# A change to a kernel

A Trainium2 kernel in raw Bass. Each change is traced through the code before it is run; then its result is given, and at the end why.

## The inputs

From the reference program:

~~~python
D_MODEL = 1024
BATCH = 1
SEQ = 2048
DEPTH = 2
GRID_W = 64
CTX_LEN = 256
HEAD_DIM = 64
N_Q_HEADS = 12
N_KV_HEADS = 4
Q_PER_KV = N_Q_HEADS // N_KV_HEADS
ATTN_W = N_Q_HEADS * HEAD_DIM
KV_W = N_KV_HEADS * HEAD_DIM
ROPE_THETA = 10000.0
ROPE_PAIRS = HEAD_DIM // 4
Q_BLOCK = 128
N_FGROUPS = 4
FGROUP_W = 64
FNET_W = N_FGROUPS * FGROUP_W
EVEN_MIX_W = ATTN_W + FNET_W
EVEN_IN_W = 2 * ATTN_W + 2 * KV_W + 2 * FNET_W
EVEN_SPLITS = [ATTN_W, 2 * ATTN_W, 2 * ATTN_W + KV_W, 2 * ATTN_W + 2 * KV_W, 2 * ATTN_W + 2 * KV_W + FNET_W]
MLSTM_HEADS = 4
MLSTM_HEAD_DIM = 256
MLSTM_W = MLSTM_HEADS * MLSTM_HEAD_DIM
CHUNK = 128
N_GATES = 4 * MLSTM_HEADS
ODD_IN_W = 5 * MLSTM_W + N_GATES
ODD_SPLITS = [MLSTM_W, 2 * MLSTM_W, 3 * MLSTM_W, 4 * MLSTM_W, 5 * MLSTM_W]
N_EVEN = (DEPTH + 1) // 2
N_ODD = DEPTH // 2
ALPHA = (2.0 * DEPTH) ** 0.25
BETA = (8.0 * DEPTH) ** -0.25
EPS = 1e-6
kernel_name = 'hybrid_gqa_fnet_mlstm_prefix_dit'
_drawn_inputs = setup_inputs
def setup_inputs(seed: int = 0) -> dict:
    key = jax.random.key(seed)
    ks = jax.random.split(key, 17)
    nrm = lambda k, shape, std: jax.random.normal(k, shape, jnp.float32) * std
    lin = jnp.linspace(3.0, 6.0, MLSTM_HEADS, dtype=jnp.float32)
    zer = jnp.zeros((MLSTM_HEADS,), jnp.float32)
    gate_base = jnp.concatenate([zer, lin, zer, lin])
    return {
        'x': nrm(ks[0], (BATCH, SEQ, D_MODEL), 1.0),
        'c': nrm(ks[1], (BATCH, D_MODEL), 1.0),
        'ctx': nrm(ks[2], (BATCH, CTX_LEN, D_MODEL), 1.0),
        'c_ctx': nrm(ks[3], (D_MODEL,), 1.0),
        'ada_w': nrm(ks[4], (DEPTH, D_MODEL, 3 * D_MODEL), 0.5 * D_MODEL ** -0.5),
        'ada_b': nrm(ks[5], (DEPTH, 3 * D_MODEL), 0.02),
        'post_ln_gain': 1.0 + nrm(ks[6], (DEPTH, D_MODEL), 0.02),
        'post_ln_bias': nrm(ks[7], (DEPTH, D_MODEL), 0.02),
        'even_w_in': nrm(ks[8], (N_EVEN, D_MODEL, EVEN_IN_W), D_MODEL ** -0.5),
        'even_q_gain': 1.0 + nrm(ks[9], (N_EVEN, HEAD_DIM), 0.02),
        'even_k_gain': 1.0 + nrm(ks[10], (N_EVEN, HEAD_DIM), 0.02),
        'even_f_gain': 1.0 + nrm(ks[11], (N_EVEN, N_FGROUPS, FGROUP_W), 0.02),
        'even_w_fmix': nrm(ks[12], (N_EVEN, N_FGROUPS, FGROUP_W, FGROUP_W), FGROUP_W ** -0.5),
        'even_w_out': nrm(ks[13], (N_EVEN, EVEN_MIX_W, D_MODEL), BETA * EVEN_MIX_W ** -0.5),
        'odd_w_in': nrm(ks[14], (N_ODD, D_MODEL, ODD_IN_W), D_MODEL ** -0.5),
        'odd_gate_bias': gate_base + nrm(ks[15], (N_ODD, N_GATES), 0.1),
        'odd_w_out': nrm(ks[16], (N_ODD, MLSTM_W, D_MODEL), BETA * MLSTM_W ** -0.5),
    }
def setup_inputs(seed=0):
    import zlib
    import numpy as np
    out = dict(_drawn_inputs(seed))
    spreads = {}
    factors = {'even_q_gain': 8.0, 'even_k_gain': 8.0, 'even_f_gain': 21.807}
    for name, (base, spread) in spreads.items():
        noise = np.random.default_rng([zlib.crc32(name.encode()), seed]).standard_normal(out[name].shape)
        drawn = base * np.exp(spread * noise) if base else spread * noise
        out[name] = __import__('jax').numpy.asarray(drawn.astype(out[name].dtype))
    for name, factor in factors.items():
        out[name] = (out[name] * factor).astype(out[name].dtype)
    return out
~~~

## The kernel

This version passes the check below. Parts that the changes do not touch are left out, as marked.

~~~python
from contextlib import ExitStack
import numpy as np
import concourse.bass as bass
from concourse import mybir
F32 = mybir.dt.float32
F32R = mybir.dt.float32r
ALU = mybir.AluOpType
ACT = mybir.ActivationFunctionType
AX = mybir.AxisListType
P = 128
D = 1024
KD = D // P
SEQ, CTX = 2048, 256
T = SEQ + CTX
NT = T // P
CT = CTX // P
LT = SEQ // P
GRID_W = 64
HD = 64
NQ, NKV = 12, 4
QPK = NQ // NKV
QW, KVW, FW = NQ * HD, NKV * HD, 256
MH, MD = 4, 256
W0_COLS = 2560
W1_COLS = 5 * D
CH = 512
# ... lines 27 to 31 left out
VW = HD
class Memory:
    def __init__(self, nc):
        self.nc, self.stack, self.all, self.sems = nc, ExitStack(), ExitStack(), []
    def sb(self, name, shape, dt=F32):
        return self.stack.enter_context(self.nc.sbuf_tensor(name, shape, dt))
    def ps(self, name, shape=(P, 512)):
        return self.stack.enter_context(self.nc.psum_tensor(name, list(shape), F32))
    def sem(self, name, count=None):
        new = [self.nc.alloc_semaphore(name if count is None else f"{name}{i}") for i in range(count or 1)]
        self.sems += new
        return new[0] if count is None else new
# ... lines 44 to 46 left out
    def end(self):
        self.stack.close()
        self.stack = ExitStack()
        if self.sems:
            self.nc.all_engine_barrier()
            self.nc.clear_and_free_semaphores(self.sems)
            self.nc.all_engine_barrier()
            self.sems = []
class Steps:
    def __init__(self, eng, sem, base=0):
        self.eng, self.sem, self.base, self.n = eng, sem, base, 0
# ... lines 58 to 68 left out
        self.wbuf, self.bias = m.sb(tag + "w", [P, nbuf, KD // 2, CH]), m.sb(tag + "bias", [1, 2, CH])
        self.rows, self.grow = m.sb(tag + "rows", [P, CH]), m.sb(tag + "grow", [2, CH])
# ... lines 71 to 74 left out
        self.row_out, self.stored, self.done = m.sem(tag + "row_out"), m.sem(tag + "stored"), m.sem(tag + "done")
    def load(self, eng, i):
        l, c, h = self.pieces[i]
        if i >= self.nbuf:
            eng.wait_ge(self.mm, i - self.nbuf + 1)
        src = self.a["ada_w"][l, h * 512:(h + 1) * 512, c * CH:(c + 1) * CH]
        eng.dma_start(self.wbuf[:, i % self.nbuf], src.rearrange("(k p) n -> p k n", p=P)).then_inc(self.ld[i % self.nbuf], 16)
        if h == 0:
            n = i // 2
            if n >= 2:
                eng.wait_ge(self.mm, 2 * n - 2)
            eng.dma_start(self.bias[:, n % 2, :], self.a["ada_b"][l:l + 1, c * CH:(c + 1) * CH]).then_inc(self.b_ld[n % 2], 16)
# ... lines 87 to 117 left out
    def store(self, act, n):
        l, c = self.chunks[n]
        if self.turns[n]:
            return
        r = n - sum(self.turns[:n])
        act.wait_ge(self.row_mm, r + 1)
        act.wait_ge(self.stored, 16 * r)
        self.nc.scalar.activation(self.grow[:], self.prow[0:2, :], ACT.Copy).then_inc(self.row_out, 1)
        act.wait_ge(self.row_out, r + 1)
        act.dma_start(self.s["gates"][l, :, (c - 4) * CH:(c - 3) * CH], self.grow[:]).then_inc(self.stored, 16)
# ... lines 128 to 135 left out
    def all_stored(self, act):
        act.wait_ge(self.stored, 16 * (len(self.chunks) - sum(self.turns)))
# ... lines 138 to 192 left out
        self.gain_ld, self.ld, self.stored = m.sem("hq_gain_ld"), m.sem("hq_ld", 3), m.sem("hq_stored")
# ... lines 194 to 200 left out
    def load(self, sp, t):
        if t >= 3:
            sp.wait_ge(self.sq_done, t - 2)
            sp.wait_ge(self.px_done, t - 2)
            sp.wait_ge(self.table_done, t - 2)
        sp.dma_start(self.x[:, t % 3, 0:QW], self.s["proj0"][t * P:(t + 1) * P, 0:QW]).then_inc(self.ld[t % 3], 16)
        sp.dma_start(self.rope[:, t % 3], self.a["rope"][t * P:(t + 1) * P]).then_inc(self.ld[t % 3], 16)
    def loaded(self, eng, t):
        eng.wait_ge(self.ld[t % 3], 32 * (t // 3) + 32)
    def store(self, sp, t):
        sp.wait_ge(self.hi_done, t + 1)
        sp.wait_ge(self.lo_done, t + 1)
        pairs = self.s["q"].rearrange("(i e) (w d) n -> e w d i n", e=2, w=2)
        for e in range(2):
            for w, part in enumerate((self.hi, self.lo)):
                sp.dma_start(pairs[e, w, :, :, t * P:(t + 1) * P],
                             part[e * HD:(e + 1) * HD].rearrange("p b i n -> p (b i) n").bitcast(F32)).then_inc(self.stored, 16)
# ... lines 218 to 228 left out
    def constants(self, dve):
        self.nc.vector.memset(self.eps[:], HD * EPS).then_inc(self.const, 1)
        self.nc.vector.memset(self.power[:], -0.5).then_inc(self.const, 1)
# ... lines 232 to 249 left out
    def sums(self, dve, t):
        dve.wait_ge(self.sq_done, t + 1)
        if t >= 2:
            dve.wait_ge(self.rs_done, t - 1)
        self.nc.vector.tensor_reduce(self.ss[:, t % 2].rearrange("p (s h) -> p s h", s=3), self.sq, AX.X, ALU.add).then_inc(self.ss_done, 1)
# ... lines 255 to 284 left out
class GateRows:
    def __init__(self, nc, m, s, cols, dec, room, tp, hf):
        self.nc, self.s, self.cols, self.dec, self.tp, self.hf = nc, s, cols, dec, tp, hf
# ... lines 288 to 307 left out
        self.end = (slice(P - 1, P), slice(0, 1))
# ... lines 309 to 314 left out
    def load(self, sp):
        for d in range(2):
            for kind, row in enumerate((8 + 4 * d, 4 * d)):
                for g in range(4):
                    src = self.s["graw"][32 * g + row:32 * g + row + MH, :].rearrange("h (c n) -> (h c) n", n=P)
                    sp.dma_start(self.parts[d][kind][:, g, :], src).then_inc(self.ld, 16)
# ... lines 321 to 372 left out
    def scans(self, dve):
        V, do = self.nc.vector, self.do
        for d in range(2):
            dve.wait_ge(self.f_sum[d], 2)
            dve.wait_ge(self.i_sum[d], 2)
            step = 1 if d == 0 else -1
# ... lines 379 to 424 left out
        for sem in self.hf:
# ... lines 426 to 432 left out
    def columns(self, dve):
        V, do, cols = self.nc.vector, self.do, self.cols
# ... lines 435 to 440 left out
def projections(nc, m, a, s, keep, layer, cols=None, dec=None):
# ... lines 442 to 444 left out
    NCH = (W0_COLS, W1_COLS)[layer] // CH
    GATED = (3, 6)[layer]
    NAR = CH if L0 else CH // 2
    steps = [(c, t) for c in range(NCH) for t in range(0 if L0 or c < 4 else CT, NT)]
# ... lines 449 to 451 left out
    K, RING, NST, NACC, PIECES, NX = len(steps), 3 if L0 else 4, 3, 3, 2, 3
# ... lines 453 to 487 left out
    out_done, out_act, stored, warm_done = m.sem(tag + "out"), m.sem(tag + "out_act"), m.sem(tag + "stored", NST), m.sem(tag + "warm_d")
# ... lines 489 to 504 left out
    with nc.Block() as block:
        @block.sync
        def _(sp):
# ... lines 508 to 515 left out
            for k, (c, t) in enumerate(steps):
# ... lines 517 to 525 left out
                if turned_q[k]:
                    row, token = c * CH - C1_Q + (k - pair_of[k]) * 2 * P, (steps[pair_of[k]][1] - CT) * P
# ... lines 528 to 691 left out
        def _(dve):
# ... lines 693 to 721 left out
            def out_of_psum(k):
# ... lines 723 to 728 left out
                st = stage[:, k % NST, :]
# ... lines 730 to 836 left out
class SecondProjection:
# ... lines 838 to 842 left out
    def __init__(self, nc, m, a, s):
        self.nc, self.a, self.s, self.stack, self.rows = nc, a, s, ExitStack(), ExitStack()
# ... lines 845 to 917 left out
    def w_add(self, eng, p, i, parts=range(4)):
# ... lines 919 to 938 left out
        if p is not None and i in self.SUMS:
# ... lines 940 to 953 left out
    def constants(self, pool):
        self.nc.gpsimd.memset(self.half[:], -0.5).then_inc(self.ready, 1)
        self.nc.gpsimd.memset(self.eps[:], EPS).then_inc(self.ready, 1)
# ... lines 957 to 977 left out
def queries_and_sums(nc, m, a, s, keep, w):
    tag, NX, RING, NH, NACC, NST = "pa_", 2, 4, 4, 3, 3
    TOK, PAIRS, LAT = w.tokens, w.pairs, w.latent
# ... lines 981 to 984 left out
    sums = m.sb(tag + "sums", [P, 2, 4, P])
# ... lines 986 to 991 left out
    hi_done, lo_done, mm_done, out_done, stored = m.sem(tag + "hi"), m.sem(tag + "lo"), m.sem(tag + "mm"), m.sem(tag + "out"), m.sem(tag + "stored", NST)
# ... lines 993 to 1006 left out
    with nc.Block() as block:
        @block.sync
        def _(sp):
# ... lines 1010 to 1012 left out
            def rows(pair):
# ... lines 1014 to 1025 left out
            def query_out(k):
                pair, step = divmod(k, 4)
                sp.wait_ge(out_done, k + 1)
                row, token = step * 2 * P, (TOK[2 * pair] - CT) * P
# ... lines 1030 to 1186 left out
        def _(pe):
# ... lines 1188 to 1205 left out
            def query_step(k):
                pair, step = divmod(k, 4)
# ... lines 1208 to 1236 left out
def seven_products(nc, m, s, keep, w, cols, dec):
# ... lines 1238 to 1255 left out
    stored = m.sem(tag + "stored", 4)
# ... lines 1257 to 1269 left out
    with nc.Block() as block:
        @block.sync
        def _(sp):
            def store(kind, u):
                p, pair = UNITS[u]
                t = w.tokens[2 * pair] + kind // 2
                width = CH // 2 if gated[u] else CH
                at = w.COLUMNS[p] + kind % 2 * width
                finished(sp, kind, u)
                sp.dma_start(s["proj1"][t * P:(t + 1) * P, at:at + width], out[:, kind, 0:width]).then_inc(stored[kind], 16)
# ... lines 1280 to 1305 left out
        def _(act):
            def load(g):
                u, i = divmod(g, 7)
                if g >= NSTG:
                    act.wait_ge(lo_done, g - NSTG + 1)
                act.dma_start(stg[:, g % NSTG].rearrange("p k n -> p (k n)"), s["hsum"][UNITS[u][1], w.ROWS[i]]).then_inc(ld[g % NSTG], 16)
# ... lines 1312 to 1369 left out
        def _(pool):
# ... lines 1371 to 1373 left out
            def gate(kind, u):
# ... lines 1375 to 1377 left out
                G.tensor_tensor(o[:, Z], o[:, Z], f[:, Z], ALU.mult).then_inc(z_done[kind], 1)
                pool.wait_ge(z_done[kind], n + 1)
                G.tensor_tensor(o[:, O], o[:, Z], f[:, O], ALU.mult).then_inc(gate_done[kind], 1)
# ... lines 1381 to 1467 left out
        def _(pe):
            for j in range(N):
                u, i = divmod(j, 7)
                p = UNITS[u][0]
                if gate_step(j) == 22:
                    gr.turned(pe, keep["ident"])
# ... lines 1474 to 1483 left out
def second_projection(nc, m, a, s, keep, cols, dec, w):
    w.weights(m)
    outer, m.stack = m.stack, ExitStack()
    queries_and_sums(nc, m, a, s, keep, w)
    m.free()
    w.rows.close()
    seven_products(nc, m, s, keep, w, cols, dec)
    m.free()
    m.stack = outer
    m.end()
# ... lines 1494 to 1497 left out
def over_turns(eng, count, before, body, after=None):
# ... lines 1499 to 1506 left out
    if after:
        after()
def tile(fn, count, n, p, v, step):
    q = (p + step) % 2
# ... lines 1511 to 1516 stand in the diff
    WIDE = C_GATE - QW
    V_AT, U_AT = C_V - QW, C_U - QW
    raw = m.sb("hd_raw", [P, NR_RAW, WIDE])
    rope = m.sb("hd_rope", [P, NR_RAW, 2, 32])
# ... lines 1521 to 1524 left out
    px = m.sb("hd_px", [P, 2, NKV, HD])
    turn = m.sb("hd_turn", [P, NKV, HD])
    rot = m.sb("hd_rot", [P, 2, NKV, 2, HD])
    un = m.sb("hd_un", [P, 2, FW])
    gk, gf = m.sb("hd_gk", [P, HD]), m.sb("hd_gf", [P, FW])
    rows = m.sb("hd_rows", [P, T // 2], F32R)
    tk = [m.ps(f"hd_tk{i}") for i in range(2)]
    gain_ld, fgain_ld, ld = m.sem("hd_gain_ld"), m.sem("hd_fgain_ld"), m.sem("hd_ld", NR_RAW)
    fixed_done, g_done, gf_done, table_done = (m.sem("hd_" + x) for x in ("fixed", "g", "gf", "table_done"))
    sq_done, eps_done, rs_done = (m.sem("hd_" + x) for x in ("sq_done", "eps_done", "rs_done"))
    px_done, turn_done, rot_done, un_done = (m.sem("hd_" + x) for x in ("px_done", "turn_done", "rot_done", "un_done"))
    tk_done, khi_done, klo_done, rows_done, row_ld = (m.sem("hd_" + x) for x in ("tk_done", "khi_done", "klo_done", "rows_done", "row_ld"))
    un_stored = m.sem("hd_un_stored", 2)
# ... lines 1538 to 1543 stand in the diff
            def load(n):
                sp.dma_start(raw[:, n % NR_RAW, :], s["proj0"][n * P:(n + 1) * P, QW:C_GATE]).then_inc(ld[n % NR_RAW], 16)
                sp.dma_start(rope[:, n % NR_RAW], a["rope"][n * P:(n + 1) * P]).then_inc(ld[n % NR_RAW], 16)
            load(0)
            sp.dma_start(mod.sel[:], a["mod_sel"]).then_inc(mod.const, 16)
            sp.dma_start(mod.sil[:], s["sil"]).then_inc(mod.const, 16)
            for n in range(NR_RAW):
# ... lines 1551 to 1557 stand in the diff
                    sp.wait_ge(un_done, NU * (n + 1))
                    sp.wait_ge(table_done, n + 1)
# ... lines 1560 to 1570 stand in the diff
            def squares(n):
                act.wait_ge(ld[n % NR_RAW], 32 * (n // NR_RAW) + 32)
                if n >= 2:
                    act.wait_ge(rs_done, n - 1)
                if n:
                    act.wait_ge(sq_done, n)
                r = raw[:, n % NR_RAW, :]
                nc.scalar.activation(vres[:, n].rearrange("p h d -> p (h d)"), r[:, V_AT:U_AT], ACT.Copy)
                for i in range(NS):
                    at = i * HD if i < NKV else U_AT + (i - NKV) * HD
                    x = nc.scalar.activation(sq[:, i, :], r[:, at:at + HD], ACT.Square, accum_out=ss[:, n % 2, i:i + 1])
                x.then_inc(sq_done, 1)
            def high_part(n):
                act.wait_ge(tk_done, n + 1)
                nc.scalar.activation(kres[:, 0:NKV, n * P:(n + 1) * P], four(tk[n % 2]), ACT.Copy).then_inc(khi_done, 1)
            act.dma_start(gk[:], a["qk_gain"][:, QW:QW + HD].broadcast_to([P, HD])).then_inc(gain_ld, 16)
            act.dma_start(gf[:], a["f_gain"].broadcast_to([P, FW])).then_inc(fgain_ld, 16)
            squares(0)
            for n in range(NT):
                if n + 1 < NT:
                    squares(n + 1)
                if n:
# ... lines 1593 to 1601 stand in the diff
            def tables(n):
                pool.wait_ge(ld[n % NR_RAW], 32 * (n // NR_RAW) + 32)
                if n >= 2:
                    pool.wait_ge(px_done, n - 1)
                nc.gpsimd.tensor_tensor(table[:, n % 2].rearrange("p c (i d) -> p c i d", i=2), rope[:, n % NR_RAW].unsqueeze(2).broadcast_to([P, 2, 2, 32]),
                                        gk[:].rearrange("p (i d) -> p i d", i=2).unsqueeze(1).broadcast_to([P, 2, 2, 32]), ALU.mult).then_inc(table_done, 1)
# ... lines 1608 to 1620 left out
            pool.wait_ge(g_done, 1)
            tables(0)
            norms(0)
            for n in range(NT):
                if n + 1 < NT:
# ... lines 1626 to 1631 stand in the diff
        def _(dve):
# ... lines 1633 to 1638 stand in the diff
            def products(n):
                p = n % 2
                dve.wait_ge(table_done, n + 1)
                if n:
                    dve.wait_ge(turn_done, 2 * n)
                x = raw[:, n % NR_RAW, 0:KVW].rearrange("p (h d) -> p h d", d=HD)
                V.tensor_tensor(px[:], x.unsqueeze(1).broadcast_to([P, 2, NKV, HD]),
                                table[:, p].unsqueeze(2).broadcast_to([P, 2, NKV, HD]), ALU.mult).then_inc(px_done, 1)
# ... lines 1647 to 1652 left out
            def scaled(n):
# ... lines 1654 to 1658 left out
                V.tensor_tensor(rot[:, p], turn[:].unsqueeze(2).broadcast_to([P, NKV, 2, HD]),
                                rs[:, p, 0:NKV].unsqueeze(2).unsqueeze(3).broadcast_to([P, NKV, 2, HD]), ALU.mult).then_inc(rot_done, 1)
            def normal(n):
# ... lines 1662 to 1664 left out
                for i in range(NU):
                    V.scalar_tensor_tensor(un[:, p, i * HD:(i + 1) * HD], raw[:, n % NR_RAW, U_AT + i * HD:U_AT + (i + 1) * HD],
                                           rs[:, p, NKV + i:NKV + i + 1], gf[:, i * HD:(i + 1) * HD], ALU.mult, ALU.mult).then_inc(un_done, 1)
            def low_part(n):
                dve.wait_ge(khi_done, n + 1)
                V.tensor_tensor(kres[0:HD, NKV:2 * NKV, n * P:(n + 1) * P], four(tk[n % 2])[0:HD],
                                kres[0:HD, 0:NKV, n * P:(n + 1) * P].bitcast(F32), ALU.subtract).then_inc(klo_done, 1)
            dve.wait_ge(gain_ld, 16)
            V.tensor_scalar(gk[:], gk[:], float(HD) ** 0.5, None, ALU.mult).then_inc(g_done, 1)
# ... lines 1674 to 1676 left out
            V.tensor_scalar(gf[:], gf[:], float(HD) ** 0.5, None, ALU.mult).then_inc(gf_done, 1)
            dve.wait_ge(gf_done, 1)
            for n in range(NT):
                if n:
# ... lines 1681 to 1690 stand in the diff
            for n in range(NT):
                p = n % 2
                pe.wait_ge(rot_done, n + 1)
                if n >= 2:
                    pe.wait_ge(klo_done, n - 1)
                    pe.wait_ge(khi_done, n - 1)
# ... lines 1697 to 1708 stand in the diff
    LAT = NP > 1
    TOTAL = NKV * NB
    RING, QB = 6, 2 if LAT else TOTAL
    U = 3 if LAT else 1
# ... lines 1713 to 1719 left out
    qa, qb = m.sb(tag + "qa", [P, QB, W], F32R), m.sb(tag + "qb", [P, QB, W], F32R)
    qx = m.sb(tag + "qx", [P, QB, W], F32R) if LAT else qa
    e = m.sb(tag + "e", [P, RING, 2, W])
    mx = m.sb(tag + "mx", [P, NX])
    negm = m.sb(tag + "negm", [P, QB, nq], F32R)
    acc_d, acc_p = m.sb(tag + "acc_d", [P, 2, W]), m.sb(tag + "acc_p", [P, 2, W])
    asum, ot = m.sb(tag + "asum", [P, 2, W]), m.sb(tag + "ot", [P, 2, W])
    rden = m.sb(tag + "rden", [P, nq])
    NO = 2 if LAT else TOTAL
    o = m.sb(tag + "o", [P, NO, nq, HD])
    fold, ones = m.sb(tag + "fold", [P, P]), m.sb(tag + "ones", [P, 1])
    st = [m.ps(tag + f"st{i}", (P, 2, 512)) for i in range(2)]
    slots = [m.ps(tag + f"sx{i}") for i in range(3)]
    acc = m.ps(tag + "acc")
    fo = slots[2]
    NSX = 3 if LAT else 2
    assert not LAT or (NX + 1) % NSX == 0 and NX % NSX == 2
    fold_ld, ones_done, zero_done = m.sem(tag + "fold_ld"), m.sem(tag + "ones"), m.sem(tag + "zero")
    x_ld, q_ld, row_ld = (m.sem(tag + x, QB) for x in ("x_ld", "q_ld", "row_ld"))
    sx_mm, sx_max, negm_done = m.sem(tag + "sx_mm"), m.sem(tag + "sx_max"), m.sem(tag + "negm")
    st_mm, e_done, pv_mm = m.sem(tag + "st_mm"), m.sem(tag + "e"), m.sem(tag + "pv_mm")
    add_d, add_p, comb_done, asum_done = (m.sem(tag + x) for x in ("add_d", "add_p", "comb", "asum"))
    ot_done, fold_mm, rden_done, o_done = (m.sem(tag + x) for x in ("ot", "fold_mm", "rden", "o"))
    stored = m.sem(tag + "stored", 2)
    fixed = lambda n: isinstance(n, int)
    def over_blocks(eng, body):
# ... lines 1746 to 1750 left out
        for g in range(NKV):
# ... lines 1752 to 1760 left out
    use = lambda n, v: (v if LAT else 0)
    pair = lambda p, j: (NP * p + j) % RING
    prev_p = lambda p, back: (p - back) % 2 if LAT else p - back
    with nc.Block() as block:
        @block.sync
        def _(sp):
            sp.dma_start(fold[:], a["fold"]).then_inc(fold_ld, 16)
            def load_x(n, p):
                h = n // nb
                cols = bass.ds((q0 + (n % nb) * nq) * P, W)
                sp.dma_start(qx[:, p, :].bitcast(F32), s["q"][bass.ds(h, 1), :, cols].rearrange("h p n -> p (h n)")).then_inc(x_ld[p], 16)
            def load(n, p):
                h = n // nb
                cols = bass.ds((q0 + (n % nb) * nq) * P, W)
                sp.dma_start(qa[:, p, :].bitcast(F32), s["q"][bass.ds(h, 1), :, cols].rearrange("h p n -> p (h n)")).then_inc(q_ld[p], 16)
                sp.dma_start(qb[0:HD, p, :].bitcast(F32), s["q"][bass.ds(h, 1), 0:HD, cols].rearrange("h p n -> p (h n)")).then_inc(q_ld[p], 16)
            def row(n, p):
                sp.wait_ge(negm_done, n + 1)
                if fixed(n) and n == 0:
                    sp.wait_ge(zero_done, 1)
                for i in range(nq):
                    sp.dma_start(qb[HD:HD + 1, p, i * P:(i + 1) * P].bitcast(F32), negm[:, p, i:i + 1].bitcast(F32)).then_inc(row_ld[p], 16)
            def store(n, p):
                sp.wait_ge(o_done, n + 1)
                h = n // nb
                rows = bass.ds((q0 + (n % nb) * nq) * P, W)
                sp.dma_start(s["attn"][rows, bass.ds(h * HD, HD)].rearrange("(t p) d -> p t d", p=P), o[:, p % NO]).then_inc(stored[p % 2], 16)
            for n in range(QB):
                if LAT:
                    load_x(n, n)
                load(n, n)
            if LAT:
                row(0, 0)
            def body(g, n, p, v, nxt):
                more = LAT and not (fixed(n) and n + 2 >= TOTAL)
                if more:
                    sp.wait_ge(sx_mm, (n + 1) * NX)
# ... lines 1798 to 1802 left out
                if more:
                    sp.wait_ge(st_mm, (n + 1) * NP)
# ... lines 1805 to 1810 left out
        def _(act):
            def weights(n, p, j):
                k = n * NP + j
                act.wait_ge(st_mm, k + 1)
                if not (fixed(k) and k < RING):
                    act.wait_ge(pv_mm, k - RING + 1)
                    if not LAT:
                        act.wait_ge(asum_done, k - RING + 1)
# ... lines 1819 to 1824 left out
                nc.scalar.activation(e[:, pair(p, j), :, :], st[(NP * p + j) % 2][:, :, 0:W], ACT.Exp).then_inc(e_done, 1)
            def out(n, p):
                act.wait_ge(pv_mm, (n + 1) * NP)
                if not (fixed(n) and n < 2):
                    act.wait_ge(fold_mm, n - 1)
                nc.scalar.activation(ot[:, p % 2, :], acc[:, 0:W], ACT.Copy).then_inc(ot_done, 1)
# ... lines 1831 to 1838 left out
        def _(pool):
            nc.gpsimd.memset(ones[:], 1.0).then_inc(ones_done, 1)
            def sums(n, p):
                pool.wait_ge(e_done, n * NP + 6)
                if not (fixed(n) and n == 0):
                    pool.wait_ge(asum_done, n)
                nc.gpsimd.tensor_tensor(acc_p[:], e[:, pair(p, 2)], e[:, pair(p, 5)], ALU.add).then_inc(add_p, 1)
                for i, j in enumerate(IN_POOL[2:]):
                    pool.wait_ge(e_done, n * NP + j + 1)
# ... lines 1848 to 1853 left out
                if not (fixed(n) and n < 2):
                    pool.wait_ge(fold_mm, n - 1)
                nc.gpsimd.tensor_tensor(asum[:, p % 2, :], acc_p[:, 0, :], acc_p[:, 1, :], ALU.add).then_inc(asum_done, 1)
# ... lines 1857 to 1860 left out
            else:
                pool.wait_ge(zero_done, 1)
                for n in range(TOTAL):
                    pool.wait_ge(negm_done, n + 1)
                    for i in range(nq):
                        pool.dma_start(qb[HD:HD + 1, n, i * P:(i + 1) * P].bitcast(F32), negm[:, n, i:i + 1].bitcast(F32)).then_inc(row_ld[n], 16)
        @block.vector
        def _(dve):
# ... lines 1869 to 1875 left out
            def bias(n, p, v):
                dve.wait_ge(sx_max, (n + 1) * NX)
                if not (fixed(n) and n < QB):
                    dve.wait_ge(row_ld[p], v * (16 * nq))
                V.tensor_reduce(negm[:, p, :], mx[:].rearrange("p (s c) -> p s c", s=nq), AX.X, ALU.max, negate=True).then_inc(negm_done, 1)
# ... lines 1881 to 1889 left out
            def norm(n, p, v):
                dve.wait_ge(fold_mm, n + 1)
                V.reciprocal(rden[:], fo[:, 0:nq * (HD + 1)].rearrange("p (s d) -> p s d", s=nq)[:, :, HD]).then_inc(rden_done, 1)
                dve.wait_ge(rden_done, n + 1)
                if LAT and not (fixed(n) and n < 2):
                    dve.wait_ge(stored[p % 2], v * 16)
                V.tensor_tensor(o[:, p % NO], fo[:, 0:nq * (HD + 1)].rearrange("p (s d) -> p s d", s=nq)[:, :, 0:HD],
                                rden[:].unsqueeze(2).broadcast_to([P, nq, HD]), ALU.mult).then_inc(o_done, 1)
# ... lines 1898 to 1930 left out
        def _(pe):
            mm = nc.tensor.matmul
            def high_scores(n, p, v, g, x):
                if x == 0:
                    pe.wait_ge(x_ld[p], (v + 1) * 16) if LAT else pe.wait_ge(q_ld[p], 32)
                if not (fixed(n) and n == 0 and x < NSX):
                    pe.wait_ge(sx_max, n * NX + (min(x - 1, 0) if LAT and x < NSX else x + 1 - NSX))
                if LAT and x == 2 and not (fixed(n) and n < 3):
                    pe.wait_ge(o_done, n - 2)
                lo, width = spans[x % NS]
                i = x // NS
                mm(slots[x % NSX][:, 0:width], qx[:, p, i * P:(i + 1) * P], kres[:, g, lo:lo + width], start=True, stop=True).then_inc(sx_mm, 1)
            def scores(g, n, p, v, j):
# ... lines 1944 to 1950 left out
                for t in range(2):
                    keys = slice((2 * j + t) * P, (2 * j + t + 1) * P)
# ... lines 1953 to 1955 left out
            def values(g, n, p, j):
                pe.wait_ge(e_done, n * NP + j + 1)
                if j == 0 and not (fixed(n) and n == 0):
                    pe.wait_ge(ot_done, n)
                for t in range(2):
                    y = mm(acc[t * HD:(t + 1) * HD, 0:W], vres[:, 2 * j + t, g, :], e[:, pair(p, j), t, :], start=(j == 0), stop=(j == NP - 1))
                y.then_inc(pv_mm, 1)
            def folded(n, p):
# ... lines 1964 to 1969 left out
                for i in range(nq):
                    at, cols = i * (HD + 1), slice(i * P, (i + 1) * P)
# ... lines 1972 to 2018 left out
class OutWeights:
    def __init__(self, nc, m, layer, w, depth):
        tag = f"ow{layer}_"
        self.nc, self.w, self.tag, self.depth = nc, w, tag, depth
        self.whi, self.wlo = m.sb(tag + "whi", [P, KD, D], F32R), m.sb(tag + "wlo", [P, KD, D], F32R)
        self.wst = m.sb(tag + "wst", [P, depth, D])
    def signals(self, m):
        self.ld, self.hi, self.lo = m.sem(self.tag + "ld", self.depth), m.sem(self.tag + "hi"), m.sem(self.tag + "lo")
    def load(self, eng, k):
        if k >= self.depth:
            eng.wait_ge(self.lo, k - self.depth + 1)
        eng.dma_start(self.wst[:, k % self.depth], self.w[k * P:(k + 1) * P, :]).then_inc(self.ld[k % self.depth], 16)
# ... lines 2031 to 2036 left out
def fourier(nc, m, a, s, keep, out_weights):
    jobs = ((0, CT, "dft_ctx"), (CT, LT, "dft_lat"))
    H, Q = LT // 2, LT // 4
# ... lines 2040 to 2050 left out
    pg, py, po = m.ps("fo_pg"), [m.ps(f"fo_py{i}") for i in range(2)], [m.ps(f"fo_po{i}") for i in range(2)]
# ... lines 2052 to 2054 left out
    y_mm, y_out, back_out, o_mm, o_out, stored = m.sem("fo_y_mm"), m.sem("fo_y_out"), m.sem("fo_back_out"), m.sem("fo_o_mm"), m.sem("fo_o_out"), m.sem("fo_stored", NO)
    out_weights.signals(m)
    sums = [(0, 0, H + 1), (0, 1, H + 2)] + [(1, r, r) for r in (0, 8, 4, 2, 6, 1, 3, 5, 7)]
# ... lines 2058 to 2062 left out
    with nc.Block() as block:
        @block.sync
        def _(sp):
# ... lines 2066 to 2073 left out
            for n, (y, flip) in enumerate(outs):
# ... lines 2075 to 2077 left out
                rows = s["four"][0:CTX] if j == 0 else s["four"][CTX:T]
# ... lines 2079 to 2181 left out
        def _(pe):
# ... lines 2183 to 2203 left out
            for y, (j, r, slot) in enumerate(sums):
# ... lines 2205 to 2214 left out
                for h in range(2):
                    cols = slice(h * P, (h + 1) * P)
# ... lines 2217 to 2228 left out
def mixer_out(nc, m, a, s, keep, layer, out, out_weights, following=None):
# ... lines 2230 to 2251 left out
    nrm_done, fin_done, stored, ready, h_sum = m.sem(tag + "nrm"), m.sem(tag + "fin"), m.sem(tag + "stored", 2), m.sem(tag + "ready"), m.sem(tag + "hsum")
    acc_out = m.sem(tag + "acc_out")
    first = lambda n: isinstance(n, int) and n == 0
    with nc.Block() as block:
        @block.sync
        def _(sp):
            def constants():
                for i in range(2 if L0 else 1):
                    sp.dma_start(gate[:, i, :], s["gates"][layer, i:i + 1, :].broadcast_to([P, D])).then_inc(const, 16)
                sp.dma_start(gain[:], a["post_gain"][layer:layer + 1].broadcast_to([P, D])).then_inc(const, 16)
                sp.dma_start(beta[:], a["post_bias"][layer:layer + 1].broadcast_to([P, D])).then_inc(const, 16)
            def inputs(n, p, v):
                sp.wait_ge(y_done[p], v)
                rows = bass.ds((n + t0) * P, P)
# ... lines 2266 to 2305 left out
        def _(pool):
# ... lines 2307 to 2309 left out
            def post(n, p, v):
# ... lines 2311 to 2318 left out
                rows = out[bass.ds(n * P, P), :]
# ... lines 2320 to 2338 left out
        def _(dve):
            K = 3
            def sums(n, p, v):
# ... lines 2342 to 2356 left out
            def norm(n, p, v):
                c = Steps(dve, chain, n * K + 2)
                dve.wait_ge(rstd_done, n + 1)
                c.did(nc.vector.tensor_scalar(r[:], r[:], mv[:, 0:1], rstd[:], ALU.subtract, ALU.mult))
                c.wait()
                dve.wait_ge(stored[p], 16 * v)
                nc.vector.tensor_tensor(fin[:, p, :], r[:], gain[:], ALU.mult).then_inc(nrm_done, 1)
                assert c.n + 2 == K
# ... lines 2365 to 2413 left out
def mlstm(nc, m, a, s, keep, cols, dec, out_weights):
# ... lines 2415 to 2434 left out
    dw_done, sw_done, in_mm, st_mm, up_mm, vw_done = (m.sem("ml_" + x) for x in ("dw_d", "sw_d", "in", "st", "up", "vw_d"))
    inter_done, total_done, den_done, h_done, up_done = (m.sem("ml_" + x) for x in ("inter_d", "total_d", "den_d", "h_d", "up_d"))
    zeroed = m.sem("ml_zeroed")
    stored = [m.sem(f"ml_stored{i}") for i in range(RING)]
# ... lines 2439 to 2444 left out
    before = [sum(fresh[:u]) for u in range(NU + 1)]
    bank = lambda u: 0 if u <= NU // 2 else u % 2
# ... lines 2447 to 2449 left out
    with nc.Block() as block:
        @block.sync
        def _(sp):
            sp.dma_start(mask[:], a["mask"].rearrange("d p n -> p d n")).then_inc(const, 16)
            sp.wait_ge(ready, 2)
            def load(d, p, c, latent):
                rows = slice(c * P, (c + 1) * P)
                sp.dma_start(kb[:, d, p, :], s["proj1"][rows, C1_K:C1_K + D]).then_inc(ld[d][p], 16)
                if latent:
                    tokens = slice((c - CT) * P, (c - CT + 1) * P)
                    sp.dma_start(qt[:, d, p], s["qt"][:, tokens].rearrange("(k p) n -> p k n", p=P)).then_inc(ld[d][p], 16)
                    sp.dma_start(bound[:, d, p], s["mrow"][d * MH:(d + 1) * MH, rows].unsqueeze(0).broadcast_to([P, MH, P])).then_inc(ld[d][p], 16)
                sp.dma_start(vb[:, d, p, :, 0:MD], s["proj1"][rows, C1_V:C1_V + D].rearrange("p (h n) -> p h n", n=MD)).then_inc(ld[d][p], 16)
# ... lines 2463 to 2472 left out
        def _(pool):
# ... lines 2474 to 2484 left out
            def store(g):
                v, p, d = groups[g]
                pool.wait_ge(h_done, (g + 1) * MH)
                rows = chunk(v, p, d) - CT
                pool.dma_start(s["h"][d, rows * P:(rows + 1) * P, :], h[:, g % RING, :]).then_inc(stored[g % RING], 16)
# ... lines 2490 to 2597 left out
        def _(pe):
# ... lines 2599 to 2618 left out
            def scores(u):
                v, p, d, hh, c = units[u]
                if not fresh[u]:
                    return
                pe.wait_ge(tr_out, u + 1)
                if before[u] >= 2:
                    pe.wait_ge(sc_out, before[u] - 1)
                for k in range(2):
                    x = mm(psc[u % 2][:, 0:P], kt[:, u % 3, k, :], qt[:, d, p, 2 * hh + k, :], start=(k == 0), stop=(k == 1))
                x.then_inc(sc_mm, 1)
            def outputs(u):
# ... lines 2630 to 2642 left out
                x.then_inc(st_mm, 1)
# ... lines 2644 to 2646 left out
            for u in range(NU):
                if u + 1 < NU:
                    turned(u + 1)
                scores(u)
# ... lines 2651 to 2655 left out
def laid_out(x, c, ctx, c_ctx, ada_w, ada_b, post_ln_gain, post_ln_bias, even_w_in, even_q_gain, even_k_gain,
# ... lines 2657 to 2659 left out
    a["c_cols"] = np.stack([c[0].reshape(KD, P).T, c_ctx.reshape(KD, P).T], -1)
# ... lines 2661 to 2666 left out
    a["qk_gain"] = np.concatenate([even_q_gain] * NQ + [even_k_gain] * NKV, 1)
# ... lines 2668 to 2681 left out
    for kind, row in ((0, 0), (1, 8), (2, 4), (3, 12)):
        wg[:, row:row + MH] = w[:, 5 * D + kind * MH:5 * D + (kind + 1) * MH]
        gb[row:row + MH, 0] = odd_gate_bias[0, kind * MH:(kind + 1) * MH]
    a["w_gate"], a["gate_bias"] = wg, gb
    return {n: np.ascontiguousarray(np.asarray(v)) for n, v in a.items()}
def tables():
    t = {"ident": np.eye(P)}
    t["mod_sel"] = np.concatenate([np.tile(np.eye(32)[:, 0:2], (4, 1)), np.eye(P)[:, 0:1] * (np.arange(32) < 2)], 1)
    t["fold"] = np.concatenate([np.concatenate([np.eye(HD)] * 2), np.zeros((P, P - HD))], 1)
# ... lines 2691 to 2694 left out
    rope = np.zeros((T, 2, 32))
# ... lines 2696 to 2709 left out
def program(nc, a, out):
    m = Memory(nc)
    dram = lambda name, shape: nc.dram_tensor(name, list(shape), F32, kind="Internal").ap()
    s = {
        "gates": dram("s_gates", (2, 2, D)),
        "sil": dram("s_sil", (P, KD, 32)),
        "proj0": dram("s_proj0", (T, W0_COLS)),
        "un": dram("s_un", (T, FW)),
        "q": dram("s_q", (NQ, P, T)),
        "attn": dram("s_attn", (T, QW)),
        "four": dram("s_four", (T, FW)),
        "x1": dram("s_x1", (T, D)),
        "hsum": dram("s_hsum", (NT // 2, 7, P, CH)),
        "proj1": dram("s_proj1", (T, 4 * D)),
        "qt": dram("s_qt", (D, SEQ)),
        "graw": dram("s_graw", (P, T)),
        "mrow": dram("s_mrow", (2 * MH, T)),
# ... lines 2727 to 2729 left out
    keep = {}
    for name, shape in (("mod", [P, 2, 2, NT, KD]), ("ident", [P, P])):
        keep[name] = m.all.enter_context(nc.sbuf_tensor("keep_" + name, shape, F32))
    modulation(nc, m, a, s, keep)
    projections(nc, m, a, s, keep, 0)
    kres, vres = m.sb("kres", [P, 2 * NKV, T], F32R), m.sb("vres", [P, NT, NKV, VW])
# ... lines 2736 to 2743 stand in the diff
    out_weights = OutWeights(nc, m, 0, a["w_out0"], 2)
    weights_stack, m.stack = m.stack, ExitStack()
    fourier(nc, m, a, s, keep, out_weights)
    m.end()
    second = SecondProjection(nc, m, a, s)
    mixer_out(nc, m, a, s, keep, 0, s["x1"], out_weights, second)
    weights_stack.close()
    cols, dec = m.sb("cols", [P, 2, 4, MH, NT]), m.sb("dec", [P, 2 * MH * NT])
    scan_stack, m.stack = m.stack, ExitStack()
    second_projection(nc, m, a, s, keep, cols, dec, second)
    out_weights = OutWeights(nc, m, 1, a["w_out1"], 1)
    weights_stack, m.stack = m.stack, ExitStack()
    mlstm(nc, m, a, s, keep, cols, dec, out_weights)
    m.end()
    mixer_out(nc, m, a, s, keep, 1, out[0], out_weights)
# ... lines 2759 to 2772 left out
~~~

## The check

Each version is built for the chip and then run in the instruction-level simulator with its race detector on. The run must end, and the outputs must be finite and agree with the reference within bounds. A version can fail by a data race, a semaphore race, a deadlock, NaN or inf, wrong values, a read of memory that it has not written, or a refusal by the build. The simulator fills memory that was never written with NaN and refuses most reads of bytes that still belong to an earlier tile. The race detector takes semaphore waits and drains, with what follows from them, as order. Queue order serves between TensorE's matmuls and transposes, except in the row-tile case below; on another engine it does not order a compute instruction's write after an earlier compute instruction's read, whatever the distance. It also counts as data races, when nothing orders them, two engines on one PSUM bank and 32-partition quadrant, reads included; two matmuls from different row tiles of one tiling mode into one bank and quadrant; and two Pool instructions in which different Q7 cores both read or both write the same 16 partitions, the cores being counted from each operand's start partition. A wait on an engine's compute instruction covers its earlier compute instructions. Most reads of SBUF or PSUM bytes last written under another tensor's name are refused, padding included.

## Change 1, to the kernel above

~~~diff
--- before.py
+++ after.py
@@ -1511,6 +1511,105 @@
     w = v + (p + step - q) // 2
     if not isinstance(n, int) or 0 <= n + step < count:
         fn(n + step, q, w)
+class ContextAttention:
+    def __init__(self, nc, m, a, s, kres, vres):
+        self.nc, self.a, self.s, self.kres, self.vres = nc, a, s, kres, vres
+        self.W = W = CT * P
+        self.qa, self.qb = m.sb("ca_qa", [P, NQ, W], F32R), m.sb("ca_qb", [P, NQ, W], F32R)
+        self.negm = m.sb("ca_negm", [P, NQ, CT], F32R)
+        self.e, self.asum, self.ot = m.sb("ca_e", [P, 2, CT, W]), m.sb("ca_asum", [P, 2, W]), m.sb("ca_ot", [P, 2, W])
+        self.rden, self.o = m.sb("ca_rden", [P, 2, CT]), m.sb("ca_o", [P, NQ, CT, HD])
+        self.fold, self.ones = m.sb("ca_fold", [P, P]), m.sb("ca_ones", [P, 1])
+        self.sx, self.st, self.res = m.ps("ca_sx", (P, CT, W)), m.ps("ca_st", (P, CT, W)), m.ps("ca_res")
+        self.fo = self.sx[:, 0, 0:CT * (HD + 1)].rearrange("p (s d) -> p s d", s=CT)
+        self.q_ld, self.fold_ld, self.row_ld, self.stored = m.sem("ca_q_ld", NKV), m.sem("ca_fold_ld"), m.sem("ca_row_ld", NQ), m.sem("ca_stored")
+        self.fixed, self.sx_mm, self.negm_done, self.st_mm, self.e_done = (m.sem("ca_" + x) for x in ("fixed", "sx_mm", "negm", "st_mm", "e"))
+        self.pv_mm, self.asum_done, self.ot_done, self.fold_mm = (m.sem("ca_" + x) for x in ("pv_mm", "asum", "ot", "fold_mm"))
+        self.rden_done, self.o_done = m.sem("ca_rden"), m.sem("ca_o_done")
+    def load(self, sp, g):
+        mine = slice(QPK * g, QPK * (g + 1))
+        if g == 0:
+            sp.dma_start(self.fold[:], self.a["fold"]).then_inc(self.fold_ld, 16)
+        sp.dma_start(self.qa[:, mine, :].bitcast(F32), self.s["q"][mine, :, 0:self.W].rearrange("h p n -> p h n")).then_inc(self.q_ld[g], 16)
+        sp.dma_start(self.qb[0:HD, mine, :].bitcast(F32), self.s["q"][mine, 0:HD, 0:self.W].rearrange("h p n -> p h n")).then_inc(self.q_ld[g], 16)
+    def constants(self, dve):
+        self.nc.vector.memset(self.qb[HD:P].bitcast(F32), 0.0).then_inc(self.fixed, 1)
+        self.nc.vector.memset(self.ones[:], 1.0).then_inc(self.fixed, 1)
+    def high_scores(self, pe, n):
+        pe.wait_ge(self.q_ld[n // QPK], 32)
+        if n:
+            pe.wait_ge(self.negm_done, n)
+        if n >= 5:
+            pe.wait_ge(self.o_done, n - 4)
+        for i in range(CT):
+            x = self.nc.tensor.matmul(self.sx[:, i, :], self.qa[:, n, i * P:(i + 1) * P], self.kres[:, n // QPK, 0:self.W], start=True, stop=True)
+        x.then_inc(self.sx_mm, 1)
+    def bias(self, dve, n):
+        dve.wait_ge(self.sx_mm, n + 1)
+        self.nc.vector.tensor_reduce(self.negm[:, n, :], self.sx[:], AX.X, ALU.max, negate=True).then_inc(self.negm_done, 1)
+    def row(self, pool, n):
+        pool.wait_ge(self.negm_done, n + 1)
+        if n == 0:
+            pool.wait_ge(self.fixed, 1)
+        for i in range(CT):
+            pool.dma_start(self.qb[HD:HD + 1, n, i * P:(i + 1) * P].bitcast(F32), self.negm[:, n, i:i + 1].bitcast(F32)).then_inc(self.row_ld[n], 16)
+    def scores(self, pe, n):
+        g = n // QPK
+        pe.wait_ge(self.row_ld[n], 16 * CT)
+        if n:
+            pe.wait_ge(self.e_done, n)
+        for t in range(CT):
+            keys = slice(t * P, (t + 1) * P)
+            self.nc.tensor.matmul(self.st[:, t, :], self.kres[:, g, keys], self.qa[:, n, :], start=True, stop=False)
+            x = self.nc.tensor.matmul(self.st[:, t, :], self.kres[:, NKV + g, keys], self.qb[:, n, :], start=False, stop=True)
+        x.then_inc(self.st_mm, 1)
+    def exponentials(self, act, n):
+        act.wait_ge(self.st_mm, n + 1)
+        if n >= 2:
+            act.wait_ge(self.pv_mm, n - 1)
+            act.wait_ge(self.asum_done, n - 1)
+        self.nc.scalar.activation(self.e[:, n % 2], self.st[:], ACT.Exp).then_inc(self.e_done, 1)
+    def values(self, pe, n):
+        pe.wait_ge(self.e_done, n + 1)
+        if n:
+            pe.wait_ge(self.ot_done, n)
+        for t in range(CT):
+            x = self.nc.tensor.matmul(self.res[t * HD:(t + 1) * HD, 0:self.W], self.vres[:, t, n // QPK, :], self.e[:, n % 2, t, :], start=True, stop=True)
+        x.then_inc(self.pv_mm, 1)
+    def sums(self, dve, n):
+        dve.wait_ge(self.e_done, n + 1)
+        if n >= 2:
+            dve.wait_ge(self.fold_mm, n - 1)
+        self.nc.vector.tensor_tensor(self.asum[:, n % 2, :], self.e[:, n % 2, 0, :], self.e[:, n % 2, 1, :], ALU.add).then_inc(self.asum_done, 1)
+    def out(self, act, n):
+        act.wait_ge(self.pv_mm, n + 1)
+        if n >= 2:
+            act.wait_ge(self.fold_mm, n - 1)
+        self.nc.scalar.activation(self.ot[:, n % 2, :], self.res[:, 0:self.W], ACT.Copy).then_inc(self.ot_done, 1)
+    def folded(self, pe, n):
+        if n == 0:
+            pe.wait_ge(self.fold_ld, 16)
+            pe.wait_ge(self.fixed, 2)
+        else:
+            pe.wait_ge(self.o_done, n)
+        pe.wait_ge(self.negm_done, min(n + 5, NQ))
+        pe.wait_ge(self.ot_done, n + 1)
+        pe.wait_ge(self.asum_done, n + 1)
+        for i in range(CT):
+            cols = slice(i * P, (i + 1) * P)
+            self.nc.tensor.matmul(self.fo[:, i, 0:HD], self.ot[:, n % 2, cols], self.fold[:, 0:HD], start=True, stop=True)
+            x = self.nc.tensor.matmul(self.fo[:, i, HD:HD + 1], self.asum[:, n % 2, cols], self.ones[:], start=True, stop=True)
+        x.then_inc(self.fold_mm, 1)
+    def norm(self, dve, n):
+        dve.wait_ge(self.fold_mm, n + 1)
+        self.nc.vector.reciprocal(self.rden[:, n % 2, :], self.fo[:, :, HD]).then_inc(self.rden_done, 1)
+        dve.wait_ge(self.rden_done, n + 1)
+        self.nc.vector.tensor_tensor(self.o[:, n], self.fo[:, :, 0:HD], self.rden[:, n % 2, :].unsqueeze(2).broadcast_to([P, CT, HD]), ALU.mult).then_inc(self.o_done, 1)
+    def store(self, pool, n):
+        pool.wait_ge(self.o_done, n + 1)
+        pool.dma_start(self.s["attn"][0:self.W, n * HD:(n + 1) * HD].rearrange("(t p) d -> p t d", p=P), self.o[:, n]).then_inc(self.stored, 16)
+    def all_stored(self, pool):
+        pool.wait_ge(self.stored, 16 * NQ)
 def heads(nc, m, a, s, keep, kres, vres):
     NU, NR_RAW = FW // HD, 4
     NS = NKV + NU
@@ -1538,6 +1637,12 @@
     mod = Modulation(nc, m, "hm_", a, s, [(0, 4), (0, 5)] + [(1, c) for c in range(6)], 4, 1)
     PIECES = len(mod.pieces)
     four = lambda t: t[:].rearrange("p (h n) -> p h n", n=P)
+    ca = ContextAttention(nc, m, a, s, kres, vres)
+    END = NQ + 7
+    def blocks(eng, n, *steps):
+        for step, lag in steps:
+            if 0 <= n - lag < NQ:
+                step(eng, n - lag)
     with nc.Block() as block:
         @block.sync
         def _(sp):
@@ -1551,7 +1656,15 @@
                 if n:
                     load(n)
                 mod.load(sp, n)
+            ca.load(sp, 0)
             for n in range(NT):
+                if 0 < n < NKV:
+                    ca.load(sp, n)
+                if n == 3:
+                    sp.wait_ge(rows_done, 2)
+                    for h in range(NKV):
+                        for i in range(2):
+                            sp.dma_start(kres[HD:P, NKV + h, i * (T // 2):(i + 1) * (T // 2)].bitcast(F32), rows[0:HD].bitcast(F32)).then_inc(row_ld, 16)
                 if n + NR_RAW < NT:
                     sp.wait_ge(sq_done, n + 1)
                     sp.wait_ge(px_done, n + 1)
@@ -1560,11 +1673,6 @@
                     load(n + NR_RAW)
                 if n + NR_RAW < PIECES:
                     mod.load(sp, n + NR_RAW)
-                if n == 4:
-                    sp.wait_ge(rows_done, 2)
-                    for h in range(NKV):
-                        for i in range(2):
-                            sp.dma_start(kres[HD:P, NKV + h, i * (T // 2):(i + 1) * (T // 2)].bitcast(F32), rows[0:HD].bitcast(F32)).then_inc(row_ld, 16)
             sp.wait_ge(row_ld, 32 * NKV)
         @block.scalar
         def _(act):
@@ -1593,9 +1701,12 @@
                     high_part(n - 1)
                 if n >= 2 and n % 2 == 0:
                     mod.collect(act, n // 2 - 1)
+                blocks(act, n, (ca.exponentials, 5), (ca.out, 6))
                 if n >= 3 and n % 2:
                     mod.store(act, n // 2 - 1)
             high_part(NT - 1)
+            for n in range(NT, END):
+                blocks(act, n, (ca.exponentials, 5), (ca.out, 6))
             mod.all_stored(act)
         @block.gpsimd
         def _(pool):
@@ -1626,6 +1737,10 @@
                     tables(n + 1)
                     norms(n + 1)
                 store_un(n)
+                blocks(pool, n, (ca.row, 3), (ca.store, 8))
+            for n in range(NT, END + 1):
+                blocks(pool, n, (ca.row, 3), (ca.store, 8))
+            ca.all_stored(pool)
             for p in range(2):
                 pool.wait_ge(un_stored[p], 16 * (NT // 2))
         @block.vector
@@ -1633,6 +1748,7 @@
             V = nc.vector
             V.memset(eps[:], HD * EPS).then_inc(fixed_done, 1)
             V.memset(half[:], -0.5).then_inc(fixed_done, 1)
+            ca.constants(dve)
             V.memset(rows[:].bitcast(F32), 0.0).then_inc(rows_done, 1)
             dve.wait_ge(rows_done, 1)
             V.memset(rows[0:1].bitcast(F32), 1.0).then_inc(rows_done, 1)
@@ -1681,10 +1797,15 @@
                     products(n)
                     turned(n)
                 scaled(n)
+                blocks(dve, n, (ca.bias, 3))
                 normal(n)
+                blocks(dve, n, (ca.norm, 7))
                 if n:
                     low_part(n - 1)
+                blocks(dve, n, (ca.sums, 6))
             low_part(NT - 1)
+            for n in range(NT, END):
+                blocks(dve, n, (ca.norm, 7), (ca.sums, 6))
             mod.spread(dve, keep, 1)
         @block.tensor
         def _(pe):
@@ -1697,12 +1818,20 @@
                 for i in range(NKV):
                     tr = nc.tensor.transpose(four(tk[p])[:, i, :], rot[:, p, i].rearrange("p e d -> p (e d)"), keep["ident"][:])
                 tr.then_inc(tk_done, 1)
+                if n == 5:
+                    pe.wait_ge(row_ld, 32 * NKV)
+                blocks(pe, n, (ca.folded, 7), (ca.scores, 5), (ca.values, 6))
                 if n == 0:
                     pe.wait_ge(mod.const, 32)
                 if n < PIECES:
                     mod.products(pe, n)
                 if n >= 2 and n % 2 == 0:
                     mod.fold(pe, n // 2 - 1)
+                if n == 2:
+                    pe.wait_ge(khi_done, CT)
+                blocks(pe, n, (ca.high_scores, 2))
+            for n in range(NT, END):
+                blocks(pe, n, (ca.folded, 7), (ca.scores, 5), (ca.values, 6))
 def attention(nc, m, a, s, keep, kres, vres, tag, q0, nq, nb, nk):
     W = nq * P
     NP, NB = nk // 2, QPK * nb
@@ -2736,8 +2865,6 @@
     attention_stack, m.stack = m.stack, ExitStack()
     heads(nc, m, a, s, keep, kres, vres)
     m.end()
-    attention(nc, m, a, s, keep, kres, vres, "ac_", 0, CT, 1, CT)
-    m.end()
     attention(nc, m, a, s, keep, kres, vres, "al_", CT, 4, LT // 4, NT)
     m.end()
     attention_stack.close()
~~~

### Trace

1. The hunks, in order.
- New class `ContextAttention`: SBUF `qa`, `qb`, `negm`, `e`, `asum`, `ot`, `rden`, `o`, `fold`, `ones`; PSUM `sx`, `st` ([P, 2, 256] fp32, one bank each) and `res`; `fo` aliases `sx`; its own semaphores.
- `ca` is built inside `heads`; `END` = 19; `blocks` runs a step at index n − lag.
- SP: `ca.load` for g = 0..3; the eight `kres[HD:P, NKV + h]` DMAs move from trip 4 to trip 3 (`rows_done`, `row_ld`).
- ACT: `exponentials` lag 5, `out` lag 6.
- Pool: `row` lag 3, `store` lag 8, `all_stored`.
- DVE: `constants`; `bias` lag 3, `norm` lag 7, `sums` lag 6.
- PE: `folded` 7, `scores` 5, `values` 6, `high_scores` 2; waits on `row_ld` at n = 5 and `khi_done` at n = 2.
- The "ac_" attention call and its `m.end()` are removed.

2. Space. PSUM: `tk` 2 banks, `ca` 3 banks, and the banks of `Modulation`, which are left out, so no total forms. `fo` spans 2 × 65 = 130 columns, inside the 256 of `sx[:, 0]`. SBUF grows by about 12288 × 2 + 4096 + 2048 × 2 + 6144 + 512 bytes, near 39 KiB; several buffers of the phase are left out, so that sum is skipped.

3. What goes with the removed block. The old context attention started after `m.end()` of `heads`, an all-engine barrier that ordered every write of `kres` and `vres` before it. Each read now needs a wait that covers it. `s["q"]` is stored by the class near line 210, in an earlier phase as far as the printed lines show; its call site is left out.

4. `high_scores` reads `kres[:, g, 0:256]`, written by `high_part(0)` and `high_part(1)` on ACT. `pe.wait_ge(khi_done, CT)` at n = 2 precedes `high_scores(0)`. ACT issues `high_part(1)` in its trip 2, needing `tk_done` ≥ 2, given in PE trip 1. Ordered, and no cycle. `vres` tiles 0 and 1 come from earlier ACT instructions, covered by the same wait.

5. Is the low part of `kres` ordered before `scores(0)` in PE trip 5? Rows 0:64 come from `low_part(0)` and `low_part(1)`; the trip begins with `pe.wait_ge(klo_done, n - 1)` = 4. Rows 64:128 come from the eight DMAs, 128 counts, and `pe.wait_ge(row_ld, 32 * NKV)` = 128 stands before the block. Both writers are waited for.

6. `qb`. Rows 0:64 by DMA, `q_ld[g]` ≥ 32 waited in `high_scores(n)`, which precedes `scores(n)` on PE. Rows 64:128 by the memset, then row 64 by Pool's DMA after `pool.wait_ge(self.fixed, 1)`. `fixed` has one in-order producer, so 1 means the `qb` memset. PE waits `row_ld[n]` ≥ 32, the full count of two DMAs on a semaphore of its own, and inherits the memset through it. Nothing open here.

7. The shared bank `sx`/`fo`. PE trip n issues `folded(n-7)` first and `high_scores(n-2)` last; DVE trip n issues `bias(n-3)` and then `norm(n-7)`.
- `folded(k)` overwrites scores: the last `high_scores` before it is k+4, read by `bias(k+4)`. The wait `negm_done` ≥ min(k+5, 12) covers it: k = 0 waits 5; k = 7 and later wait 12.
- `high_scores(j)` follows `folded(j-5)` and waits `o_done` ≥ j−4, which is `norm(j-5)`: j = 5 waits 1, j = 11 waits 7. `negm_done` ≥ j covers `bias(j-1)`.
- `folded(k)` waits `o_done` ≥ k for `norm(k-1)`.
- Each `start=True` matmul is a single group; the Trainium skill's "PSUM — Partial Sum Buffer" says the first-matmul flag clears bits and leaves data, so the four `fo` pieces survive.
The bank is handed over by a wait each time.

8. Could these waits form a cycle? PE trip 7: `folded(0)` needs `bias(4)` (DVE trip 7, after `scaled(7)`, needing `high_scores(4)` from PE trip 6), `out(0)` (ACT trip 6, needing `values(0)` from PE trip 6) and `sums(0)` (DVE trip 6). `high_scores(5)` needs `norm(0)` in DVE trip 7, which needs `folded(0)`, issued earlier; `normal(7)` before it needs `rs` from `squares(7)` in ACT trip 6. DVE then runs `low_part(6)`, needing `high_part(6)` in ACT trip 7, and `sums(1)`, needing `exponentials(1)` from ACT trip 6. ACT trip 7 `exponentials(2)` needs `scores(2)` in PE trip 7, behind `row(2)` in Pool trip 5. Pool trip 8 `store(0)` needs DVE trip 7. Each wait points backward. The waits of `Modulation`, `norms` and `store_un` are partly left out.

9. Tail trips. NT = 18: `folded(11)` and `norm(11)` fall at n = 18, inside `range(18, 19)`; `store(11)` falls at n = 19, inside `range(18, 20)`; `bias(11)` falls at 14. `stored` is waited only at its total, 192. All twelve heads are issued.

10. `st` and `res`. `scores(n)` waits `e_done` ≥ n before overwriting `st`. Group t = 0 ends before t = 1 starts, by PE program order. `values(n)` waits `ot_done` ≥ n for `res`; its two matmuls land in different quadrants. Slot `e[n % 2]` waits `pv_mm` and `asum_done` ≥ n−1, its readers at n−2. `ot` and `asum` wait `fold_mm` ≥ n−1. These rings hold.

11. `rden`, two slots, both accesses on DVE. `norm(k)` writes `rden[:, k % 2]` with `reciprocal`; the `tensor_tensor` of `norm(k-2)` read that slot. Queue order on DVE does not order this write after that read. Is there a wait? `dve.wait_ge(self.fold_mm, n + 1)` follows `folded(k)`, which waited `o_done` ≥ k, the increment of `norm(k-1)`'s product, covering the earlier one. The chain closes it. `negm` and `o` have one slot per head.

12. Neighbours on DVE. `sums(k)` writes `asum[k % 2]`, read only by PE. The two PSUM readers: `bias` reads `sx` on DVE while ACT reads `st`, `res` and `tk`, all separate tensors of whole banks. `norm` has one PSUM input. The `sums` inputs both start at partition 0.

13. Values and legality. `negm` is the negated maximum per query row over 256 keys; row 64 of `qb` meets the row of ones in `kres`, so it is subtracted in the second matmul. `fold[:, 0:HD]` adds the two halves of `ot`; `asum` times `ones` gives the denominator. The F32R output of `tensor_reduce` is read only by DMA through a bitcast; the Trainium skill does not say more on it. Pool issues only DMAs here, none touching PSUM.

14. The moved SP block waits `rows_done` ≥ 2, produced by DVE's opening memsets with no dependence on SP. Moving it to trip 3 blocks nothing.

15. Weighing. No fault follows from the printed lines. The riskiest new access is `folded` writing `fo` into the bank that `bias` reads, closed by `pe.wait_ge(self.negm_done, min(n + 5, NQ))`, with `pe.wait_ge(self.o_done, n - 4)` on the way back. What remains is the PSUM and SBUF total and the left-out `Modulation` waits. The version is expected to pass.

Verdict before the run: it passes the check (chance of passing: 72 in 100).

### Result

The version passed the check.

## Why change 1 passed

A near version failed with a data race:

~~~text
PsumBankConflict: PSUM bank conflict (core 0): Activation READ(ca_res) and the earlier PE WRITE(ca_res) both use PSUM bank 7, partitions 0-31, and nothing orders them: the earlier instruction is PE instruction #2564 and engine Activation is only synchronized with PE instructions through #2560.
Prior Instruction I-6848 :  PE Matmult out=[dt.float32@ca_res_set+385:[[512, 128], [1, 1]]] in=[dt.float32@ca_ones_set:[[1, 128], [1, 1]], dt.float32@ca_asum_set+128:[[512, 128], [1, 128]]] start_tensor_calc=True stop_tensor_calc=True tile_size=(128, 128) tile_position=(0, 0)  update:S[ca_fold_mm]++1
[cut]
~~~

From that version to this one (the hunks that bear on the fault; one other is left out):

~~~diff
--- before.py
+++ after.py
@@ -1522,5 +1522,5 @@
         self.fold, self.ones = m.sb("ca_fold", [P, P]), m.sb("ca_ones", [P, 1])
         self.sx, self.st, self.res = m.ps("ca_sx", (P, CT, W)), m.ps("ca_st", (P, CT, W)), m.ps("ca_res")
-        self.fo = self.res[:, W:W + CT * (HD + 1)].rearrange("p (s d) -> p s d", s=CT)
+        self.fo = self.sx[:, 0, 0:CT * (HD + 1)].rearrange("p (s d) -> p s d", s=CT)
         self.q_ld, self.fold_ld, self.row_ld, self.stored = m.sem("ca_q_ld", NKV), m.sem("ca_fold_ld"), m.sem("ca_row_ld", NQ), m.sem("ca_stored")
         self.fixed, self.sx_mm, self.negm_done, self.st_mm, self.e_done = (m.sem("ca_" + x) for x in ("fixed", "sx_mm", "negm", "st_mm", "e"))
@@ -1540,4 +1540,6 @@
         if n:
             pe.wait_ge(self.negm_done, n)
+        if n >= 5:
+            pe.wait_ge(self.o_done, n - 4)
         for i in range(CT):
             x = self.nc.tensor.matmul(self.sx[:, i, :], self.qa[:, n, i * P:(i + 1) * P], self.kres[:, n // QPK, 0:self.W], start=True, stop=True)
@@ -1591,4 +1593,5 @@
         else:
             pe.wait_ge(self.o_done, n)
+        pe.wait_ge(self.negm_done, min(n + 5, NQ))
         pe.wait_ge(self.ot_done, n + 1)
         pe.wait_ge(self.asum_done, n + 1)
@@ -1816,5 +1821,5 @@
                 if n == 5:
                     pe.wait_ge(row_ld, 32 * NKV)
-                blocks(pe, n, (ca.high_scores, 3), (ca.scores, 5), (ca.values, 6), (ca.folded, 7))
+                blocks(pe, n, (ca.folded, 7), (ca.scores, 5), (ca.values, 6))
                 if n == 0:
                     pe.wait_ge(mod.const, 32)
@@ -1823,6 +1828,9 @@
                 if n >= 2 and n % 2 == 0:
                     mod.fold(pe, n // 2 - 1)
+                if n == 2:
+                    pe.wait_ge(khi_done, CT)
+                blocks(pe, n, (ca.high_scores, 2))
             for n in range(NT, END):
-                blocks(pe, n, (ca.high_scores, 3), (ca.scores, 5), (ca.values, 6), (ca.folded, 7))
+                blocks(pe, n, (ca.folded, 7), (ca.scores, 5), (ca.values, 6))
 def attention(nc, m, a, s, keep, kres, vres, tag, q0, nq, nb, nk):
     W = nq * P
~~~

The weakest place is `fo`, which has no PSUM bank of its own.

In the near version it lay in `res` at columns 256 to 385. The message names a PE write at `ca_res_set+385`, that is 256 + 65 + 64, reading `ca_ones` and `ca_asum`: the last matmul of `folded`. The Activation read of `ca_res` is `out`, on columns 0:256. `out(n)` waits `pv_mm` ≥ n + 1 but `fold_mm` only ≥ n − 1, and only from n = 2. There `folded(n-1)` was issued after `values(n)`, so nothing ordered it against `out(n)`.

The rule stands in the message and in the Trainium skill's "PSUM — Partial Sum Buffer": two engines on one bank and quadrant collide even on disjoint columns.

Here `self.fo = self.sx[:, 0, 0:CT * (HD + 1)]` takes `fo` out of `res`. Within `ContextAttention`, `res` alternates between `values` and `out` through `pv_mm` and `ot_done`. The `sx` bank changes hands by waits:
- `negm_done` ≥ min(n + 5, NQ) puts `folded(k)` after `bias(k+4)`.
- `o_done` ≥ n − 4 puts `high_scores(j)` after `norm(j-5)`.
- `o_done` ≥ n puts `folded(k)` after `norm(k-1)`.

Dropping any one of these alone is not run. The pass is a simulator result; a chip is not run.

The trace in hindsight. Step 7 decided it, by tracing the three hand-overs of the `sx`/`fo` bank, the bank into which `fo` was moved out of `res`, where the near version's fault lay. Steps 10 and 12 covered `res`, the bank named in that message.

Steps 2, 3 and 8 rested on left-out lines, among them the banks of `Modulation` and several buffers of the phase, the place where `s["q"]` is stored, and the waits of `Modulation`, `norms` and `store_un`. The pass settles these for the build and the simulator: the space fits, `s["q"]` is written before `ca.load`, and no cycle forms. It also settles step 13's open point that the F32R output of `tensor_reduce` builds.

To carry over. When a change places a second result inside an existing PSUM tensor, list every engine that touches that bank and find a wait between each pair in both directions, using the actual issue order and lags. Disjoint columns of one bank and quadrant give no protection.
